# A change to a kernel

A Trainium2 kernel in Tile for eight cores. Each change is traced through the code before it is run; then its result is given, and at the end why.

## The inputs

From the reference program:

~~~python
D_MODEL = 1024
BATCH = 1
SEQ = 512
DEPTH = 2
HEAD_DIM = 64
A_HEADS = 8
A_Q_RANK = 256
A_KV_RANK = 128
A_NOPE_DIM = 64
A_ROPE_DIM = 32
A_V_DIM = 64
B_HEADS = 8
B_BRANCHES = ((128, 1), (512, 4), (2048, 16))
C_HEADS = 16
GRID_W = 64
NA_ROWS = 8
NA_COLS = 16
NA_COL_BLOCK = 16
NA_BAND = NA_COL_BLOCK + NA_COLS
D_FF = -(-8 * D_MODEL // (3 * 256)) * 256
ROPE_THETA = 10000.0
EPS = 1e-6
Q_BLOCK = 128
NEG_INF = -1e30
N_EVEN = (DEPTH + 1) // 2
N_ODD = DEPTH // 2
EVEN_IN_COLS = A_Q_RANK + A_KV_RANK + A_ROPE_DIM + 3 * B_HEADS * HEAD_DIM
EVEN_OUT_ROWS = A_HEADS * A_V_DIM + B_HEADS * HEAD_DIM
ODD_WIDTH = C_HEADS * HEAD_DIM
kernel_name = "hybrid_mla_dilated_neighbourhood_encoder"
_drawn_inputs = setup_float32
def setup_float32(seed: int = 0) -> dict:
    key = jax.random.key(0)
    ks = jax.random.split(key, 20)
    f32 = jnp.float32
    def w(k, shape, fan_in):
        return jax.random.normal(k, shape, f32) * fan_in ** -0.5
    def gain(k, shape):
        return 1.0 + 0.05 * jax.random.normal(k, shape, f32)
    return {
        "x": jax.random.normal(ks[0], (BATCH, SEQ, D_MODEL), f32),
        "ev_norm": gain(ks[1], (N_EVEN, D_MODEL)),
        "ev_w_in": w(ks[2], (N_EVEN, D_MODEL, EVEN_IN_COLS), D_MODEL),
        "ev_q_norm": gain(ks[3], (N_EVEN, A_Q_RANK)),
        "ev_w_q_up": w(ks[4], (N_EVEN, A_Q_RANK, A_HEADS * (A_NOPE_DIM + A_ROPE_DIM)), A_Q_RANK),
        "ev_kv_norm": gain(ks[5], (N_EVEN, A_KV_RANK)),
        "ev_w_kv_up": w(ks[6], (N_EVEN, A_KV_RANK, A_HEADS * (A_NOPE_DIM + A_V_DIM)), A_KV_RANK),
        "ev_w_out": w(ks[7], (N_EVEN, EVEN_OUT_ROWS, D_MODEL), EVEN_OUT_ROWS),
        "od_norm": gain(ks[8], (N_ODD, D_MODEL)),
        "od_w_qkv": w(ks[9], (N_ODD, D_MODEL, 3 * ODD_WIDTH), D_MODEL),
        "od_rpb": 0.02 * jax.random.normal(ks[10], (N_ODD, C_HEADS, 2 * NA_ROWS - 1, 2 * NA_COLS - 1), f32),
        "od_w_out": w(ks[11], (N_ODD, ODD_WIDTH, D_MODEL), ODD_WIDTH),
        "ffn_norm": gain(ks[12], (DEPTH, D_MODEL)),
        "ffn_w_gate": w(ks[13], (DEPTH, D_MODEL, D_FF), D_MODEL),
        "ffn_w_up": w(ks[14], (DEPTH, D_MODEL, D_FF), D_MODEL),
        "ffn_w_down": w(ks[15], (DEPTH, D_FF, D_MODEL), D_FF),
        "final_norm": gain(ks[16], (D_MODEL,)),
    }
def setup_float32(seed=0):
    import zlib
    import numpy as np
    out = dict(_drawn_inputs(seed))
    spreads = {}
    factors = {'ev_norm': 4.368,
     'ev_q_norm': 8.0,
     'ev_kv_norm': 6.103,
     'od_norm': 4.986,
     'od_rpb': 21.808}
    for name, (base, spread) in spreads.items():
        noise = np.random.default_rng([zlib.crc32(name.encode()), seed]).standard_normal(out[name].shape)
        drawn = base * np.exp(spread * noise) if base else spread * noise
        out[name] = __import__('jax').numpy.asarray(drawn.astype(out[name].dtype))
    for name, factor in factors.items():
        out[name] = (out[name] * factor).astype(out[name].dtype)
    return out
def setup_inputs():
    return {k: jnp.asarray(v).astype(jnp.bfloat16) for k, v in setup_float32(0).items()}
~~~

## The kernel

This version passes the check below. Parts that the changes do not touch are left out, as marked.

~~~python
import numpy as np
import ml_dtypes
import concourse.bass as bass
from concourse import mybir
BF = mybir.dt.bfloat16
F32 = mybir.dt.float32
F16 = mybir.dt.float16
AF = mybir.ActivationFunctionType
OP = mybir.AluOpType
AX = mybir.AxisListType
GROUPS = [list(range(8))]
CORES = ("core_a", "core_b", "hbm")
NEG = -1e30
EPS = 1e-6
def input_shard_spec():
    return {
        "x": (None, CORES, None),
        "ev_w_q_up": (None, None, CORES),
        "ev_w_kv_up": (None, None, CORES),
        "ev_w_out": (None, None, CORES),
        "od_norm": (None, CORES),
        "od_rpb": (None, CORES, None, None),
# ... lines 23 to 25 left out
        "ffn_w_up": (None, None, CORES),
        "ffn_w_down": (None, CORES, None),
    }
EARLY = set("xo idf gev gev32 wl g4 rtok wd rt pdf wq wkv tq dm xcol junk xT xg hT lw lat kp pks lg latT wdh wdl cr t1 t2 "
            "qs ks kl km qm m1 m2 va0 va1".split())
LATE = set("wqkv wo2 wg1 wu1 dn1 gfin qo ko vo h2 h3 hrb hr2".split())
def _bf(a):
    return np.ascontiguousarray(np.asarray(a, np.float32).astype(ml_dtypes.bfloat16))
# ... lines 34 to 36 left out
    def rope(dim):
        inv = np.float32(10000.0) ** (-np.arange(0, dim, 2, dtype=np.float32) / np.float32(dim))
        ang = t[:, None].astype(np.float32) * inv[None, :].astype(np.float32)
        return np.cos(ang), np.sin(ang)
# ... lines 41 to 43 left out
    rt = np.zeros((128, 2, 512), np.float32)
# ... lines 45 to 47 left out
    tq = np.ones((128, 512), np.float32)
# ... lines 49 to 51 left out
    rtok = np.concatenate([ca, sa], axis=1).astype(np.float32)
    dd = np.abs(pos[:, None] - t[None, :])
    mult = (dd <= 64).astype(int) + ((dd % 4 == 0) & (dd <= 256)) + (dd % 16 == 0)
# ... lines 55 to 63 left out
    dm = lv[mult].reshape(4, 128, 512).transpose(1, 0, 2)
# ... lines 65 to 67 left out
    def nb(j, lo, hi):
        qc = 16 * j + qi[:, None]
        kc = 16 * j + kcol[None, lo:hi]
        st = np.clip(qc - 8, 0, 48)
        return np.where((kc >= st) & (kc < st + 16), 0.0, NEG)
# ... lines 73 to 79 left out
    sel = np.zeros((128, 32), np.float32)
# ... lines 81 to 85 left out
def kernel(tc, ins, outs):
    nc = tc.nc
    ET = mybir.EngineType
    with tc.manual_schedule(engines={ET.PE, ET.Activation, ET.DVE, ET.Pool, ET.SP}):
        _body(tc, ins, outs)
def _body(tc, ins, outs):
# ... lines 92 to 95 left out
    with tc.sbuf_pool(name="sb", bufs=1) as P, tc.sbuf_pool(name="wk", bufs=2) as W, \
# ... lines 97 to 99 left out
        pwarm = PW.tile([128, 512], F32, name="pwarm")
        early_cm = tc.sbuf_pool(name="early", bufs=1)
        EP = early_cm.__enter__()
        late = []
        def T(shape, dt, name):
            pool = EP if name in EARLY else late[0] if name in LATE else P
            return pool.tile(shape, dt, name=name)
        def ps(shape=(128, 512), dt=F32):
            return PP.tile(list(shape), dt, name="psa")
        queue = []
        sync_dep = mybir.DependencyInfo(mybir.DependencyClass.Sync, mybir.DependencyReason.DATA)
        def load(out, src):
            queue.append((out, src))
        def feed(n, after=None):
            for out, src in queue[:n]:
                d = sp.dma_start(out=out, in_=src)
                if after is not None:
                    tc.add_manual_dep(d.ins, after.ins.name, sync_dep, reason="pace the loads")
            del queue[:n]
        win = ins["ev_w_in"][0]
        xo = T([64, 1024], BF, "xo")
# ... lines 121 to 123 left out
        ident = ident_t[:]
        gev = T([128, 8], BF, "gev")
        sp.dma_start(out=gev[:], in_=ins["ev_norm"][0].rearrange("(k p) -> p k", p=128))
        wl = T([128, 8, 416], BF, "wl")
# ... lines 128 to 131 left out
        scr = nc.dram_tensor("rpb_pad", [2, 544], BF)
        g.memset(rp[:], 0.0)
        sp.dma_start(out=rp[:, 16:16 + 465], in_=ins["od_rpb"][0].rearrange("h a b -> h (a b)"))
        pid = sp.partition_id()
        g4 = T([128, 4], BF, "g4")
        ones_t = T([128, 128], BF, "ones")
        ones = ones_t[:]
        mhalf = T([128, 2], F32, "mhalf")
# ... lines 140 to 151 left out
        def keep_warm(n):
            for i in range(n):
                pe.matmul(pwarm[:], lhsT=warm[:, 0:128], rhs=warm[:], start=True, stop=True)
# ... lines 155 to 158 left out
        idf = T([128, 128], F32, "idf")
        v.tensor_copy(idf[:], ident)
        gev32 = T([128, 8], F32, "gev32")
# ... lines 162 to 164 left out
        km = T([128, 512], F16, "km")
        qm = T([128, 512], F16, "qm")
# ... lines 167 to 170 left out
        wd = T([128, 8, 3, 64], BF, "wd")
# ... lines 172 to 176 left out
        rtok = T([64, 32], F32, "rtok")
        load(rtok[:], rtok_d[bass.ds(pid * 64, 64), :])
        rt = T([128, 2, 512], F16, "rt")
        load(rt[:], rt_d[:, :, :])
        pdf = T([128, 128], F32, "pdf")
        load(pdf[:], pd_d[:, :])
        dm = T([128, 4, 512], BF, "dm")
        load(dm[:], dm_d[:, :, :])
        wq = T([128, 2, 128], BF, "wq")
        load(wq[:, :, 0:96], ins["ev_w_q_up"][0].rearrange("(k p) n -> p k n", p=128))
        wkv = T([128, 128], BF, "wkv")
        load(wkv[:], ins["ev_w_kv_up"][0])
        tq = T([128, 512], F16, "tq")
# ... lines 190 to 207 left out
        rev, sel = cst[:, 0:128], cst[:, 128:160]
        pair = T([128, 128], F32, "pair")
        def load_ffn(l):
            wg = T([128, 8, 352], BF, f"wg{l}")
            wu = T([128, 8, 352], BF, f"wu{l}")
            dn = T([128, 3, 1024], BF, f"dn{l}")
            gi = ins["ffn_w_gate"][l].rearrange("(k p) n -> p k n", p=128)
            ui = ins["ffn_w_up"][l].rearrange("(k p) n -> p k n", p=128)
            for k in range(0, 8, 4):
                load(wg[:, k:k + 4], gi[:, k:k + 4])
                load(wu[:, k:k + 4], ui[:, k:k + 4])
            for i, (a, b) in enumerate(((0, 128), (128, 256), (256, 352))):
                load(dn[0:b - a, i], ins["ffn_w_down"][l, a:b])
            return wg, wu, dn
        ffn_w = [load_ffn(0)]
        x_all = T([128, 8, 512], BF, "x_all")
        lat_all = T([128, 4, 2, 512], F16, "lat_all")
        rs_all = T([2, 512], BF, "rs_all")
        o_all = [[T([128, 8, 256], F16, f"o_all{l}{h}") for h in range(2)] for l in range(2)]
        h_all = [[T([128, 8, 256], BF, f"h_all{l}{h}") for h in range(2)] for l in range(3)]
        ss_all = [[T([8, 256], F32, f"ss_all{l}{h}") for h in range(2)] for l in range(3)]
        rx = [T([128, 8, 256], BF, f"rx{h}") for h in range(2)]
        hres_rx = T([128, 8, 4, 16], BF, "hres_rx")
        fx = [t[:].rearrange("p r f -> p (r f)").rearrange("p (b f) -> p b f", b=2) for t in rx]
        yv = x_all[:].rearrange("p k t -> p (k t)").rearrange("p (b f) -> p b f", b=4)
        y_all = [yv[:, b] for b in range(4)]
        shared = [x_all, lat_all, rs_all] + [b for l in (o_all, h_all, ss_all) for pr in l for b in pr] + rx + [hres_rx]
        with tc.collective(replica_groups=GROUPS, shared_outs=[b[:] for b in shared], sems=48) as cc:
            free_sems = list(cc.sems)
            def xchg(dst, src, **kw):
                sem = free_sems.pop()
                dst = dst if isinstance(dst, bass.AP) else dst[:]
                inc = cc.remote_dma_broadcast_einops(dst, src, remote_sem=sem, **kw)
                cc.wait_inc(sem, inc, acquire=[dst])
            def rsq(out, ms, tmp):
                v.tensor_scalar(tmp, ms, EPS, None, OP.add)
                n, c = out.shape
                g.tensor_tensor(out, tmp, mhalf[0:n, 0:c], OP.pow)
            def split(hi, lo, f):
                s.copy(hi, f)
                v.tensor_tensor(lo, f, hi, OP.subtract)
            def by_col(a):
                return a.rearrange("p (r c) -> p c r", r=8)
            def cols(a):
                return a.rearrange("p (c r) -> p c r", r=8)
# ... lines 253 to 297 left out
            g.tensor_tensor(kp[:, 1], pk, rtok[:, 16:32].unsqueeze(1).to_broadcast([64, 2, 16]), OP.mult)
            g.tensor_tensor(lat[:, 448:464], kp[:, 0, 0], kp[:, 1, 1], OP.subtract)
            g.tensor_tensor(lat[:, 464:480], kp[:, 0, 1], kp[:, 1, 0], OP.add)
            v.tensor_scalar(lat[:, 256:384], lf[:, 256:384], st1[:, 3:4], st0[:, 2:3], OP.mult, OP.mult)
            v.tensor_scalar(lat[:, 0:256], lf[:, 0:256], st1[:, 2:3], st0[:, 2:3], OP.mult, OP.mult)
            wdh = T([128, 8, 192], F16, "wdh")
            wdv2 = wd[:].rearrange("p k t n -> p k (t n)")
            for k in range(5):
                s.activation(wdh[:, k], wdv2[:, k], AF.Copy, scale=gev32[:, k:k + 1])
            v.tensor_tensor(wdh[:, 5:8], wdv2[:, 5:8], gev[:, 5:8].unsqueeze(2).to_broadcast([128, 3, 192]), OP.mult)
            pt2 = ps((128, 4, 64))
            for k in range(4):
                pe.transpose(pt2[:, k, :], lat[:, k * 128:(k + 1) * 128], idf[0:64, 0:64])
# ... lines 311 to 315 left out
            xres = T([128, 512], BF, "xres")
            sp.dma_start(out=xres[:], in_=x_all[:, bass.ds(pid, 1), :].rearrange("p a t -> p (a t)"))
            va = [T([128, 4, 64], F16, f"va{i}") for i in range(2)]
            cr = T([128, 2, 512], F32, "cr")
            rc0 = T([128, 4], F32, "rc0")
            t1 = T([128, 512], F32, "t1")
            t2 = T([128, 512], F32, "t2")
            prs = ps()
            pe.matmul(prs[:], lhsT=ones[0:2], rhs=rs_all[:], start=True, stop=True)
            for i in (1, 0):
                v.tensor_tensor(cr[:, i], rt[:, i], prs[:], OP.mult)
            prc = ps((128, 4))
            for b in range(4):
                pe.matmul(prc[:, b:b + 1], lhsT=rs_all[:, b * 128:(b + 1) * 128], rhs=ones[0:2, 0:1], start=True, stop=True)
            pv = ps((128, 4, 64))
            halves = [slice(0, 256), slice(256, 512)]
            pq = []
            def dil_v(blocks):
                for b in blocks:
                    for k in range(8):
                        mm = pe.matmul(pv[:, b, :], lhsT=x_all[:, k, b * 128:(b + 1) * 128], rhs=wdh[:, k, 128:192],
                                       start=(k == 0), stop=(k == 7))
                return mm
            for c in halves:
                pqk = ps((128, 256))
                for k in range(8):
                    pe.matmul(pqk[:], lhsT=wdh[:, k, 0:128], rhs=x_all[:, k, c], start=(k == 0), stop=(k == 7))
                pq.append(pqk)
            for c, pqk in zip(halves, pq):
                v.tensor_tensor(t2[:, c], pqk[:], cr[:, 1, c], OP.mult)
                v.tensor_tensor(t1[:, c], pqk[:], cr[:, 0, c], OP.mult)
            for i, c in enumerate(halves):
                pr = ps((128, 256))
                pe.matmul(pr[:], lhsT=pdf[:], rhs=t2[:, c], start=True, stop=True)
# ... lines 350 to 352 left out
                v.tensor_copy(qs[0:64].rearrange("p (c r) -> p c r", r=8)[:, :, 4 * i:4 * i + 4],
                              t1[0:64, c].rearrange("p (r c) -> p c r", r=4))
            feed(11, mm)
            v.tensor_copy(rc0[:], prc[:])
            v.tensor_tensor(va[1][:], pv[:], rc0[:].unsqueeze(2).to_broadcast([128, 4, 64]), OP.mult)
            def blk(j):
                return slice((j % 2) * 128, (j % 2) * 128 + 128)
            class Unit:
                def __init__(self, score, n, po, values, done=None):
                    self.score, self.n, self.po, self.values, self.done = score, n, po, values, done
                def a(self):
                    self.p = ps()[:, 0:self.n]
                    self.score(self.p)
                def b(self):
                    self.m = A.tile([128, 2], F32, name="mx")
                    v.tensor_reduce(self.m[:, 0:1], self.p, AX.X, OP.max, negate=True)
                    self.e = A.tile([128, 512], F16, name="e")
                    s.activation(self.e[:, 0:self.n], self.p, AF.Exp, bias=self.m[:, 0:1], accum_out=self.m[:, 1:2])
                def c(self, on_act):
                    nk = self.n // 128
                    pt = ps((128, 4, 128), F16)
                    for c in range(nk):
                        pe.transpose(pt[:, c], self.e[:, c * 128:(c + 1) * 128], id16)
                    self.et = A.tile([128, 4, 128], F16, name="et")
                    if on_act:
                        s.copy(self.et[:, 0:nk], pt[:, 0:nk])
                    else:
                        v.tensor_copy(self.et[:, 0:nk], pt[:, 0:nk])
                def d(self):
                    nk = self.n // 128
                    rc = A.tile([128, 1], F32, name="rc")
                    v.reciprocal(rc[:], self.m[:, 1:2])
                    pv = PO.tile([128, 64], F32, name="po")
                    for c in range(nk):
                        pe.matmul(pv[:], lhsT=self.et[:, c], rhs=self.values(c), start=(c == 0), stop=(c == nk - 1))
                    v.tensor_scalar(self.po, pv[:], rc[:], None, OP.mult)
            def pipeline(units, extra=(), warm=0):
                extra = dict(extra)
                n = len(units)
                at = lambda t: units[t] if 0 <= t < n else None
                for t in range(n + 4):
                    if at(t - 1):
                        at(t - 1).b()
                    if at(t):
                        at(t).a()
                        keep_warm(warm)
                    elif t < n + 3:
                        keep_warm(2)
                    if at(t - 2):
                        at(t - 2).c((t - 2) % 3 != 2)
                    if at(t - 3):
                        at(t - 3).d()
                    if at(t - 4) and at(t - 4).done:
                        at(t - 4).done()
                    if t in extra:
                        extra[t]()
            def finish_o(l, j, on):
                pt = ps((128, 128), F16)
                pe.transpose(pt[:], on, id16)
                oT = A.tile([128, 128], F16, name="oT")
                s.copy(oT[:], pt[:])
                xchg(o_all[l][j // 2][:, :, blk(j)], oT[:], repeat="R p f -> S p R f")
            on0 = [T([128, 128], F16, f"on{j}") for j in range(4)]
            def dil(j):
                def score(p):
                    q = slice(j * 128, (j + 1) * 128)
                    pe.matmul(p, lhsT=qs[:, q], rhs=ks[:], start=True, stop=False)
                    pe.matmul(p, lhsT=ident, rhs=dm[:, j], start=False, stop=True)
                return Unit(score, 512, on0[j][:, 64:128], lambda c: va[1][:, c])
            def mla(j):
                def score(p):
                    q = slice(j * 128, (j + 1) * 128)
                    pe.matmul(p, lhsT=qm[:, q], rhs=km[:], start=True, stop=True)
                return Unit(score, 512, on0[j][:, 0:64], lambda c: va[0][:, c], lambda: finish_o(0, j, on0[j][:]))
            m1 = T([96, 512], F32, "m1")
            m2 = T([96, 512], F32, "m2")
            mla_p = []
            def mla_qk():
                pkm = ps()
                for i in range(2):
                    pe.matmul(pkm[0:64], lhsT=wkv[:, 0:64], rhs=lat_all[:, 2, i, :], start=(i == 0), stop=(i == 1))
                g.tensor_scalar(wq[:, :, 96:112], wq[:, :, 80:96], -1.0, None, OP.mult)
                g.tensor_copy(wq[:, :, 112:128], wq[:, :, 64:80])
                g.tensor_tensor(km[64:96], lat_all[64:96, 3, 0], lat_all[64:96, 3, 1], OP.add)
                pqm = ps()
                for k in range(2):
                    for i in range(2):
                        pe.matmul(pqm[:], lhsT=wq[:, k, :], rhs=lat_all[:, k, i, :], start=(k + i == 0), stop=(k + i == 2))
                mla_p.extend((pkm, pqm))
            def mla_q():
                pkm, pqm = mla_p
                v.tensor_tensor(m1[64:96], pqm[64:96], tq[64:96], OP.mult)
                v.tensor_tensor(m2[64:96], pqm[96:128], tq[96:128], OP.mult)
                s.copy(km[0:64], pkm[0:64])
                s.activation(cols(qm[0:64]), by_col(pqm[0:64]), AF.Copy, scale=96.0 ** -0.5)
                v.tensor_tensor(cols(qm[64:96]), by_col(m1[64:96]), by_col(m2[64:96]), OP.add)
            def mla_v():
                pvm = ps((128, 4, 64))
                for b in range(4):
                    for i in range(2):
                        pe.matmul(pvm[:, b, :], lhsT=lat_all[:, 2, i, b * 128:(b + 1) * 128], rhs=wkv[:, 64:128], start=(i == 0), stop=(i == 1))
                s.copy(va[0][:], pvm[:])
            hres = T([128, 512], F32, "hres0")
            gf32 = T([128, 4], F32, "gf32")
            def residual():
                s.copy(cols(hres[:]), by_col(xres[:]))
                v.tensor_copy(gf32[:, 0:3], gf[:, 0:3])
            squares = {}
            def send_h(l, j, hf):
                js = slice(j * 128, j * 128 + 128)
                hb = A.tile([128, 128], BF, name="hb")
                v.tensor_scalar(hb[:], hf[:, js], gf32[:, l:l + 1], None, OP.mult)
                xchg(h_all[l][j // 2][:, :, blk(j)], hb[:], repeat="R p f -> S p R f")
                if j % 2:
                    sq = W.tile([128, 256], BF, name="sq")
                    s.activation(sq[:], hf[:, j * 128 - 128:j * 128 + 128], AF.Square)
                    squares[l, j // 2] = sq
            def send_ss(l, hh):
                pss = ps((1, 256))
                pe.matmul(pss[:], lhsT=ones[:, 0:1], rhs=squares[l, hh][:], start=True, stop=True)
                sr = W.tile([1, 256], F32, name="sr")
                s.copy(sr[:], pss[:])
                xchg(ss_all[l][hh], sr[:], repeat="R p f -> S (R p) f")
            def out_proj(l, j, w, hin, hout):
                p = ps((128, 128))
                for r in range(8):
                    pe.matmul(p[:], lhsT=w[:, r, :], rhs=o_all[l][j // 2][:, r, blk(j)], start=(r == 0), stop=(r == 7))
                js = slice(j * 128, j * 128 + 128)
                v.tensor_tensor(hout[:, js], p[:], hin[:, js], OP.add)
                send_h(2 * l, j, hout)
            def rstd_row(l, hh, rcol=None):
                pc = ps((128, 2))
                for b in range(2):
                    pe.matmul(pc[:, b:b + 1], lhsT=ss_all[l][hh][:, b * 128:(b + 1) * 128], rhs=inv1k[:], start=True, stop=True)
                if rcol is None:
                    rcol = W.tile([128, 2], F32, name="rcolw")[:]
                tm = W.tile([128, 2], F32, name="tm")
                rsq(rcol, pc[:], tm[:])
                d2 = W.tile([128, 2, 128], F32 if l == 1 else BF, name=f"d2{l % 2}")
                for b in range(2):
                    v.tensor_scalar(d2[:, b], ident, rcol[:, b:b + 1], None, OP.mult)
                return d2
            def rstd_bc(l, d2):
                p = ps((128, 256))
                pe.matmul(p[:], lhsT=ones32[:] if l == 1 else ones, rhs=d2[:], start=True, stop=True)
                r = W.tile([128, 256], F32, name="rstd")
                s.copy(r[:], p[:])
                return r
            bias = T([128, 2, 896], BF, "bias")
            def build_bias(h):
                lowv = toep[:, h, 0:248].rearrange("p (k b) -> p b k", b=31)
                topv = toep[:, h, 31:279].rearrange("p (k b) -> p b k", b=31)
                for lo, b0, b1 in ((0, 0, 48), (384, 16, 48), (640, 0, 32)):
                    for src, c0, c1 in ((lowv[:, b0:31], lo, lo + (31 - b0) * 8), (topv[:, 0:b1 - 31], lo + (31 - b0) * 8, lo + (b1 - b0) * 8)):
                        g.tensor_tensor(
                            bias[:, h, c0:c1].rearrange("p (b k) -> p b k", k=8), src,
                            nm[:, c0:c1].rearrange("p (b k) -> p b k", k=8), OP.add)
            h1 = T([128, 512], F32, "h1")
            def l0_out(j):
                out_proj(0, j, wo, hres, h1)
            pipeline([dil(0), dil(1), dil(2), mla(0), mla(1), dil(3), mla(2), mla(3)],
                     {1: mla_qk, 2: mla_q, 3: mla_v, 4: lambda: build_bias(0), 7: residual, 8: lambda: build_bias(1),
                      10: lambda: l0_out(0), 11: lambda: l0_out(1)})
            early_cm.__exit__(None, None, None)
            late_cm = tc.sbuf_pool(name="late", bufs=1)
# ... lines 518 to 529 left out
            KC = ((0, 128), (128, 256), (256, 352))
            class GateUp:
                def __init__(self, l, hl, hh):
                    self.w, self.h, self.rs, self.wait = ffn_w[l], h_all[hl][hh], (hl, hh), hh == 0
                    self.act = W.tile([128, 3, 256], BF, name="act")
                def mm(self, m, t):
                    a, b = KC[m]
                    for k in range(8):
                        mm = pe.matmul(self.p[m][0:b - a, t], lhsT=self.w[t][:, k, a:b], rhs=self.h[:, k, :], start=(k == 0), stop=(k == 7))
                    return mm
                def step(self, m):
                    if m == 0:
                        self.p = {}
                    self.p[m] = ps((128, 2, 256))
                    feed(1, self.mm(m, 0))
                    late = 1 if self.wait else 0
                    if m == 0 and not self.wait:
                        d2 = rstd_row(*self.rs)
                    if m == 1 and self.wait:
                        self.r = rstd_bc(self.rs[0], self.d2)
                    feed(1, self.mm(m, 1))
                    if m == 0 and not self.wait:
                        self.r = rstd_bc(self.rs[0], d2)
                    if m == 0 and self.wait:
                        self.d2 = rstd_row(*self.rs)
                    for i in range(m + 1):
                        if m >= late and i in self.p:
                            self.evac(i)
                            del self.p[i]
                def evac(self, m):
                    n = KC[m][1] - KC[m][0]
                    p, r, act = self.p[m], self.r, self.act
                    gg = W.tile([128, 256], F32, name="gg")
                    uu = W.tile([128, 256], BF, name="uu")
                    th = W.tile([128, 256], F32, name="th")
                    v.tensor_tensor(gg[0:n], p[0:n, 0], r[0:n], OP.mult)
                    s.activation(th[0:n], gg[0:n], AF.Tanh, scale=0.5)
                    v.scalar_tensor_tensor(uu[0:n], p[0:n, 1], 0.5, r[0:n], OP.mult, OP.mult)
                    sl = W.tile([128, 256], BF, name="sl")
                    v.scalar_tensor_tensor(sl[0:n], th[0:n], 1.0, gg[0:n], OP.add, OP.mult)
                    v.tensor_tensor(act[0:n, m], sl[0:n], uu[0:n], OP.mult)
            def down(j, act):
                part = W.tile([128, 8, 128], BF, name="part")
                for m in range(0, 8, 4):
                    p = ps((128, 4, 128))
                    for t in range(4):
                        for i, (a, b) in enumerate(KC):
                            pe.matmul(p[:, t], lhsT=ffn_w[0][2][0:b - a, i, (m + t) * 128:(m + t + 1) * 128],
                                      rhs=act[0:b - a, i, blk(j)], start=(i == 0), stop=(i == 2))
                    if m == 0:
                        s.copy(part[:, m:m + 4], p[:])
                    else:
                        v.tensor_copy(part[:, m:m + 4], p[:])
                xchg(rx[j // 2][:, :, blk(j)], part[:], rearrange="R p S f -> S p R f")
            def up_stream(j):
                js = slice(j * 128, j * 128 + 128)
                p = ps((128, 128))
                for r in range(8):
                    pe.matmul(p[:], lhsT=ident, rhs=rx[j // 2][:, r, blk(j)], start=(r == 0), stop=(r == 7))
                v.tensor_tensor(h2[:, js], p[:], h1[:, js], OP.add)
                send_h(1, j, h2)
            h2 = T([128, 512], F32, "h2")
            h3 = T([128, 512], F32, "h3")
            keep_warm(2)
            l0_out(2)
            send_ss(0, 0)
            keep_warm(1)
            l0_out(3)
            keep_warm(3)
            qo = T([128, 512], F16, "qo")
            ko = T([128, 512], F16, "ko")
            vo = T([128, 4, 2, 64], F16, "vo")
            rcol = T([128, 4], F32, "rcol")
            qkp = {}
            rr = {}
            def odd_rstd(hh):
                rr[hh] = rstd_row(1, hh, rcol[:, 2 * hh:2 * hh + 2])
            def odd_bc(hh):
                rr[hh] = rstd_bc(1, rr[hh])
            def odd_qk(hh, t):
                if t == 1:
                    qkp[hh] = ps((128, 2, 256))
                for k in range(8):
                    mm = pe.matmul(qkp[hh][:, t], lhsT=wqkv[:, k, t, :], rhs=h_all[1][hh][:, k, :], start=(k == 0), stop=(k == 7))
                feed(1, mm)
            def odd_v(hh):
                pvv = qkp[hh, 2] = ps((128, 2, 128))
                for b in range(2):
                    for k in range(8):
                        mm = pe.matmul(pvv[:, b], lhsT=h_all[1][hh][:, k, b * 128:(b + 1) * 128], rhs=wqkv[:, k, 2, :],
                                       start=(k == 0), stop=(k == 7))
                feed(2, mm)
            def odd_evac(hh):
                cs = slice(hh * 256, hh * 256 + 256)
                p, pvv, r = qkp[hh], qkp[hh, 2], rr[hh]
                v.tensor_tensor(ko[:, cs], p[:, 1], r[:], OP.mult)
                v.scalar_tensor_tensor(qo[:, cs], p[:, 0], 0.125, r[:], OP.mult, OP.mult)
                for b in range(2):
                    bb = 2 * hh + b
                    s.activation(vo[:, bb, :, 0:64], pvv[:, b].rearrange("p (h d) -> p h d", h=2), AF.Copy, scale=rcol[:, bb:bb + 1])
            g0, g1 = GateUp(0, 0, 0), GateUp(0, 0, 1)
            g0.step(0)
            send_ss(0, 1)
            g0.step(1)
            g0.step(2)
            g1.step(0)
            down(0, g0.act)
            down(1, g0.act)
            g1.step(1)
            up_stream(0)
            g1.step(2)
            up_stream(1)
            keep_warm(3)
            send_ss(1, 0)
            down(2, g1.act)
            down(3, g1.act)
            odd_rstd(0)
            win_of = ((0, 2, 384), (0, 3, 0), (1, 3, 0), (2, 2, 640))
            on1 = [T([128, 128], F16, f"on1{j}") for j in range(4)]
            def nbr(j, h):
                w0, nw, bo = win_of[j]
                n = nw * 128
                def score(p):
                    hp = slice(64 * h, 64 * h + 64)
                    pe.matmul(p, lhsT=qo[hp, j * 128:(j + 1) * 128], rhs=ko[hp, w0 * 128:w0 * 128 + n], start=True, stop=False)
                    pe.matmul(p, lhsT=rev, rhs=bias[:, h, bo:bo + n], start=False, stop=True)
                return Unit(score, n, on1[j][:, 64 * h:64 * h + 64], lambda c: vo[:, w0 + c, h],
                            (lambda: finish_o(1, j, on1[j][:])) if h else None)
            odd_qk(0, 1)
            up_stream(2)
            odd_qk(0, 0)
            odd_bc(0)
            up_stream(3)
            odd_v(0)
            odd_evac(0)
            send_ss(1, 1)
            def odd_second():
                keep_warm(2)
                odd_qk(1, 1)
                odd_qk(1, 0)
                odd_rstd(1)
                odd_v(1)
                odd_bc(1)
                odd_evac(1)
            def l1_out(j):
                out_proj(1, j, wo2, h2, h3)
            units = [nbr(j, h) for j in range(4) for h in range(2)]
            pipeline(units[0:2] + [None, None] + units[2:],
                     {2: odd_second, 9: lambda: l1_out(0), 12: lambda: l1_out(1)}, warm=1)
            feed(len(queue))
            hrb = T([128, 4, 8, 16], BF, "hrb")
            keep_warm(2)
            l1_out(2)
            send_ss(2, 0)
            keep_warm(1)
            l1_out(3)
            keep_warm(3)
            g.tensor_copy(hrb[:].rearrange("p b r t -> p (b r t)"), h3[:])
            hr2 = T([128, 8, 4, 16], BF, "hr2")
            g.tensor_copy(hr2[:], hrb[:].rearrange("p b r t -> p r b t"))
            v.tensor_copy(pair[:], cst[:, 160:288])
            def down_tok(bb, act):
                b = bb % 2
                part = W.tile([128, 1024], BF, name="part1")
                for f in range(2):
                    p = ps()
                    for i, (a0, b0) in enumerate(KC):
                        pe.matmul(p[:], lhsT=act[0:b0 - a0, i, b * 128:(b + 1) * 128],
                                  rhs=ffn_w[1][2][0:b0 - a0, i, f * 512:(f + 1) * 512], start=(i == 0), stop=(i == 2))
                    if f == 0:
                        s.copy(part[:, 0:512], p[:])
                    else:
                        v.tensor_copy(part[:, 512:1024], p[:])
                xchg(fx[bb // 2][:, b], part[:], rearrange="R (S p) f -> S (R p) f")
            ov = outs[0][0].rearrange("(r b c) d -> b c r d", r=8, b=4)
            def tail(bb):
                yq = ps((128, 256))
                for q in range(4):
                    qs_ = slice(q * 256, (q + 1) * 256)
                    pe.matmul(yq[32 * q:32 * q + 32], lhsT=sel, rhs=fx[bb // 2][:, bb % 2, qs_], start=True, stop=False)
                    for r in range(2):
                        pe.matmul(yq[32 * q:32 * q + 16, r * 128:(r + 1) * 128], lhsT=hres_rx[:, 2 * q + r, bb, :],
                                  rhs=ident, start=False, stop=(r == 1))
                st = W.tile([128, 4], F32, name="st")
                jk = W.tile([128, 256], BF, name="jk")
                s.activation(jk[:], yq[:], AF.Square, scale=1.0 / 32, accum_out=st[:, 0:1])
                pm = ps((128, 1))
                pe.matmul(pm[:], lhsT=pair[:], rhs=st[:, 0:1], start=True, stop=True)
                rsq(st[:, 2:3], pm[:], st[:, 1:2])
                y = W.tile([128, 256], BF, name="y")
                v.scalar_tensor_tensor(y[:], yq[:], st[:, 2:3], gfin[:], OP.mult, OP.mult)
                sem = free_sems.pop()
                inc = 0
                for q in range(4):
                    inc += cc.remote_dma_broadcast_einops(y_all[bb][:, q * 256:(q + 1) * 256], y[32 * q:32 * q + 16], remote_sem=sem,
                                                          repeat="R p f -> S (R p) f")
                cc.wait_inc(sem, inc, acquire=[y_all[bb]])
                sp.dma_start(out=ov[bb], in_=y_all[bb])
            g0, g1 = GateUp(1, 2, 0), GateUp(1, 2, 1)
            g0.step(0)
            send_ss(2, 1)
            xchg(hres_rx, hr2[:], rearrange="R p S b t -> S p R b t")
            g0.step(1)
            g0.step(2)
            g1.step(0)
            down_tok(0, g0.act)
            down_tok(1, g0.act)
            g1.step(1)
            tail(0)
            g1.step(2)
            tail(1)
            down_tok(2, g1.act)
            down_tok(3, g1.act)
            keep_warm(4)
            tail(2)
            tail(3)
            late_cm.__exit__(None, None, None)
~~~

## The check

Each version is built for the chip and then run in the instruction-level simulator with its race detector on. The run must end, and the outputs must be finite and agree with the reference within bounds. A version can fail by a data race, a semaphore race, a deadlock, NaN or inf, wrong values, a read of memory that it has not written, or a refusal by the build. The simulator fills memory that was never written with NaN and refuses most reads of bytes that still belong to an earlier tile. Tile gives a tile its slot at its first write; tiles of one tag take their slots in the order in which the code first writes them, while other ready work may be reordered; a deadlock over slots is found when the kernel is built.

## Change 1, to the kernel above

~~~diff
--- before.py
+++ after.py
@@ -26,7 +26,7 @@
         "ffn_w_up": (None, None, CORES),
         "ffn_w_down": (None, CORES, None),
     }
-EARLY = set("xo idf gev gev32 wl g4 rtok wd rt pdf wq wkv tq dm xcol junk xT xg hT lw lat kp pks lg latT wdh wdl cr t1 t2 "
+EARLY = set("rsb xo gev gev32 wl g4 rtok wd rt pdf wq wkv tq dm xcol junk xT xg hT lw lat kp pks lg latT wdh wdl cr t1 t2 "
             "qs ks kl km qm m1 m2 va0 va1".split())
 LATE = set("wqkv wo2 wg1 wu1 dn1 gfin qo ko vo h2 h3 hrb hr2".split())
 def _bf(a):
@@ -133,6 +133,7 @@
         g.memset(rp[:], 0.0)
         sp.dma_start(out=rp[:, 16:16 + 465], in_=ins["od_rpb"][0].rearrange("h a b -> h (a b)"))
         pid = sp.partition_id()
+        pid_v = v.partition_id()
         g4 = T([128, 4], BF, "g4")
         ones_t = T([128, 128], BF, "ones")
         ones = ones_t[:]
@@ -227,11 +228,10 @@
         h_all = [[T([128, 8, 256], BF, f"h_all{l}{h}") for h in range(2)] for l in range(3)]
         ss_all = [[T([8, 256], F32, f"ss_all{l}{h}") for h in range(2)] for l in range(3)]
         rx = [T([128, 8, 256], BF, f"rx{h}") for h in range(2)]
-        hres_rx = T([128, 8, 4, 16], BF, "hres_rx")
         fx = [t[:].rearrange("p r f -> p (r f)").rearrange("p (b f) -> p b f", b=2) for t in rx]
         yv = x_all[:].rearrange("p k t -> p (k t)").rearrange("p (b f) -> p b f", b=4)
         y_all = [yv[:, b] for b in range(4)]
-        shared = [x_all, lat_all, rs_all] + [b for l in (o_all, h_all, ss_all) for pr in l for b in pr] + rx + [hres_rx]
+        shared = [x_all, lat_all, rs_all] + [b for l in (o_all, h_all, ss_all) for pr in l for b in pr] + rx
         with tc.collective(replica_groups=GROUPS, shared_outs=[b[:] for b in shared], sems=48) as cc:
             free_sems = list(cc.sems)
             def xchg(dst, src, **kw):
@@ -298,13 +298,29 @@
             g.tensor_tensor(kp[:, 1], pk, rtok[:, 16:32].unsqueeze(1).to_broadcast([64, 2, 16]), OP.mult)
             g.tensor_tensor(lat[:, 448:464], kp[:, 0, 0], kp[:, 1, 1], OP.subtract)
             g.tensor_tensor(lat[:, 464:480], kp[:, 0, 1], kp[:, 1, 0], OP.add)
+            cr = T([128, 2, 512], F32, "cr")
+            rsb = T([128, 512], F32, "rsb")
+            rc0 = T([128, 4], F32, "rc0")
+            wdh = T([128, 8, 192], F16, "wdh")
+            wdv2 = wd[:].rearrange("p k t n -> p k (t n)")
+            def fold(k0, k1):
+                v.tensor_tensor(wdh[:, k0:k1, 0:128], wdv2[:, k0:k1, 0:128],
+                                gev[:, k0:k1].unsqueeze(2).to_broadcast([128, k1 - k0, 128]), OP.mult)
+            fold(0, 4)
+            for k in range(8):
+                s.activation(wdh[:, k, 128:192], wdv2[:, k, 128:192], AF.Copy, scale=gev32[:, k:k + 1])
             v.tensor_scalar(lat[:, 256:384], lf[:, 256:384], st1[:, 3:4], st0[:, 2:3], OP.mult, OP.mult)
             v.tensor_scalar(lat[:, 0:256], lf[:, 0:256], st1[:, 2:3], st0[:, 2:3], OP.mult, OP.mult)
-            wdh = T([128, 8, 192], F16, "wdh")
-            wdv2 = wd[:].rearrange("p k t n -> p k (t n)")
-            for k in range(5):
-                s.activation(wdh[:, k], wdv2[:, k], AF.Copy, scale=gev32[:, k:k + 1])
-            v.tensor_tensor(wdh[:, 5:8], wdv2[:, 5:8], gev[:, 5:8].unsqueeze(2).to_broadcast([128, 3, 192]), OP.mult)
+            prs = ps()
+            pe.matmul(prs[:], lhsT=ones[0:2], rhs=rs_all[:], start=True, stop=True)
+            s.copy(rsb[:], prs[:])
+            g.tensor_tensor(cr[:, 1], rt[:, 1], rsb[:], OP.mult)
+            fold(4, 8)
+            halves = [slice(0, 256), slice(256, 512)]
+            pq = []
+            pqk = ps((128, 256))
+            for k in range(4):
+                pe.matmul(pqk[:], lhsT=wdh[:, k, 0:128], rhs=x_all[:, k, halves[0]], start=(k == 0), stop=False)
             pt2 = ps((128, 4, 64))
             for k in range(4):
                 pe.transpose(pt2[:, k, :], lat[:, k * 128:(k + 1) * 128], idf[0:64, 0:64])
@@ -316,34 +332,27 @@
             xres = T([128, 512], BF, "xres")
             sp.dma_start(out=xres[:], in_=x_all[:, bass.ds(pid, 1), :].rearrange("p a t -> p (a t)"))
             va = [T([128, 4, 64], F16, f"va{i}") for i in range(2)]
-            cr = T([128, 2, 512], F32, "cr")
-            rc0 = T([128, 4], F32, "rc0")
             t1 = T([128, 512], F32, "t1")
             t2 = T([128, 512], F32, "t2")
-            prs = ps()
-            pe.matmul(prs[:], lhsT=ones[0:2], rhs=rs_all[:], start=True, stop=True)
-            for i in (1, 0):
-                v.tensor_tensor(cr[:, i], rt[:, i], prs[:], OP.mult)
-            prc = ps((128, 4))
-            for b in range(4):
-                pe.matmul(prc[:, b:b + 1], lhsT=rs_all[:, b * 128:(b + 1) * 128], rhs=ones[0:2, 0:1], start=True, stop=True)
             pv = ps((128, 4, 64))
-            halves = [slice(0, 256), slice(256, 512)]
-            pq = []
             def dil_v(blocks):
                 for b in blocks:
                     for k in range(8):
                         mm = pe.matmul(pv[:, b, :], lhsT=x_all[:, k, b * 128:(b + 1) * 128], rhs=wdh[:, k, 128:192],
                                        start=(k == 0), stop=(k == 7))
                 return mm
-            for c in halves:
-                pqk = ps((128, 256))
-                for k in range(8):
-                    pe.matmul(pqk[:], lhsT=wdh[:, k, 0:128], rhs=x_all[:, k, c], start=(k == 0), stop=(k == 7))
-                pq.append(pqk)
-            for c, pqk in zip(halves, pq):
-                v.tensor_tensor(t2[:, c], pqk[:], cr[:, 1, c], OP.mult)
-                v.tensor_tensor(t1[:, c], pqk[:], cr[:, 0, c], OP.mult)
+            for k in range(4, 8):
+                pe.matmul(pqk[:], lhsT=wdh[:, k, 0:128], rhs=x_all[:, k, halves[0]], start=False, stop=(k == 7))
+            pq.append(pqk)
+            pqk = ps((128, 256))
+            for k in range(8):
+                pe.matmul(pqk[:], lhsT=wdh[:, k, 0:128], rhs=x_all[:, k, halves[1]], start=(k == 0), stop=(k == 7))
+            pq.append(pqk)
+            v.tensor_tensor(t2[:, halves[0]], pq[0][:], cr[:, 1, halves[0]], OP.mult)
+            v.tensor_tensor(cr[:, 0], rt[:, 0], rsb[:], OP.mult)
+            v.tensor_tensor(t1[:, halves[0]], pq[0][:], cr[:, 0, halves[0]], OP.mult)
+            v.tensor_tensor(t2[:, halves[1]], pq[1][:], cr[:, 1, halves[1]], OP.mult)
+            v.tensor_tensor(t1[:, halves[1]], pq[1][:], cr[:, 0, halves[1]], OP.mult)
             for i, c in enumerate(halves):
                 pr = ps((128, 256))
                 pe.matmul(pr[:], lhsT=pdf[:], rhs=t2[:, c], start=True, stop=True)
@@ -353,6 +362,9 @@
                 v.tensor_copy(qs[0:64].rearrange("p (c r) -> p c r", r=8)[:, :, 4 * i:4 * i + 4],
                               t1[0:64, c].rearrange("p (r c) -> p c r", r=4))
             feed(11, mm)
+            prc = ps((128, 4))
+            for b in range(4):
+                pe.matmul(prc[:, b:b + 1], lhsT=rs_all[:, b * 128:(b + 1) * 128], rhs=ones[0:2, 0:1], start=True, stop=True)
             v.tensor_copy(rc0[:], prc[:])
             v.tensor_tensor(va[1][:], pv[:], rc0[:].unsqueeze(2).to_broadcast([128, 4, 64]), OP.mult)
             def blk(j):
@@ -427,25 +439,27 @@
             m1 = T([96, 512], F32, "m1")
             m2 = T([96, 512], F32, "m2")
             mla_p = []
-            def mla_qk():
-                pkm = ps()
-                for i in range(2):
-                    pe.matmul(pkm[0:64], lhsT=wkv[:, 0:64], rhs=lat_all[:, 2, i, :], start=(i == 0), stop=(i == 1))
-                g.tensor_scalar(wq[:, :, 96:112], wq[:, :, 80:96], -1.0, None, OP.mult)
-                g.tensor_copy(wq[:, :, 112:128], wq[:, :, 64:80])
-                g.tensor_tensor(km[64:96], lat_all[64:96, 3, 0], lat_all[64:96, 3, 1], OP.add)
+            g.tensor_scalar(wq[:, :, 96:112], wq[:, :, 80:96], -1.0, None, OP.mult)
+            g.tensor_copy(wq[:, :, 112:128], wq[:, :, 64:80])
+            def mla_q():
                 pqm = ps()
                 for k in range(2):
                     for i in range(2):
                         pe.matmul(pqm[:], lhsT=wq[:, k, :], rhs=lat_all[:, k, i, :], start=(k + i == 0), stop=(k + i == 2))
-                mla_p.extend((pkm, pqm))
-            def mla_q():
-                pkm, pqm = mla_p
+                mla_p.append(pqm)
+            def mla_k():
+                pqm = mla_p[0]
                 v.tensor_tensor(m1[64:96], pqm[64:96], tq[64:96], OP.mult)
                 v.tensor_tensor(m2[64:96], pqm[96:128], tq[96:128], OP.mult)
+                pkm = ps()
+                for i in range(2):
+                    pe.matmul(pkm[0:64], lhsT=wkv[:, 0:64], rhs=lat_all[:, 2, i, :], start=(i == 0), stop=(i == 1))
+                g.tensor_tensor(km[64:96], lat_all[64:96, 3, 0], lat_all[64:96, 3, 1], OP.add)
+                s.activation(cols(qm[0:64]), by_col(pqm[0:64]), AF.Copy, scale=96.0 ** -0.5)
                 s.copy(km[0:64], pkm[0:64])
-                s.activation(cols(qm[0:64]), by_col(pqm[0:64]), AF.Copy, scale=96.0 ** -0.5)
+            def mla_rot():
                 v.tensor_tensor(cols(qm[64:96]), by_col(m1[64:96]), by_col(m2[64:96]), OP.add)
+                mla_v()
             def mla_v():
                 pvm = ps((128, 4, 64))
                 for b in range(4):
@@ -511,7 +525,7 @@
             def l0_out(j):
                 out_proj(0, j, wo, hres, h1)
             pipeline([dil(0), dil(1), dil(2), mla(0), mla(1), dil(3), mla(2), mla(3)],
-                     {1: mla_qk, 2: mla_q, 3: mla_v, 4: lambda: build_bias(0), 7: residual, 8: lambda: build_bias(1),
+                     {0: mla_q, 1: mla_k, 2: mla_rot, 4: lambda: build_bias(0), 7: residual, 8: lambda: build_bias(1),
                       10: lambda: l0_out(0), 11: lambda: l0_out(1)})
             early_cm.__exit__(None, None, None)
             late_cm = tc.sbuf_pool(name="late", bufs=1)
@@ -530,32 +544,26 @@
             KC = ((0, 128), (128, 256), (256, 352))
             class GateUp:
                 def __init__(self, l, hl, hh):
-                    self.w, self.h, self.rs, self.wait = ffn_w[l], h_all[hl][hh], (hl, hh), hh == 0
+                    self.w, self.h, self.rs, self.p = ffn_w[l], h_all[hl][hh], (hl, hh), {}
                     self.act = W.tile([128, 3, 256], BF, name="act")
                 def mm(self, m, t):
                     a, b = KC[m]
                     for k in range(8):
                         mm = pe.matmul(self.p[m][0:b - a, t], lhsT=self.w[t][:, k, a:b], rhs=self.h[:, k, :], start=(k == 0), stop=(k == 7))
                     return mm
-                def step(self, m):
-                    if m == 0:
-                        self.p = {}
+                def rstd(self):
+                    self.d2 = rstd_row(*self.rs)
+                def bc(self):
+                    self.r = rstd_bc(self.rs[0], self.d2)
+                def gate(self, m):
                     self.p[m] = ps((128, 2, 256))
                     feed(1, self.mm(m, 0))
-                    late = 1 if self.wait else 0
-                    if m == 0 and not self.wait:
-                        d2 = rstd_row(*self.rs)
-                    if m == 1 and self.wait:
-                        self.r = rstd_bc(self.rs[0], self.d2)
+                def up(self, m):
                     feed(1, self.mm(m, 1))
-                    if m == 0 and not self.wait:
-                        self.r = rstd_bc(self.rs[0], d2)
-                    if m == 0 and self.wait:
-                        self.d2 = rstd_row(*self.rs)
-                    for i in range(m + 1):
-                        if m >= late and i in self.p:
-                            self.evac(i)
-                            del self.p[i]
+                def step(self, m):
+                    self.gate(m)
+                    self.up(m)
+                    self.evac(m)
                 def evac(self, m):
                     n = KC[m][1] - KC[m][0]
                     p, r, act = self.p[m], self.r, self.act
@@ -593,9 +601,6 @@
             keep_warm(2)
             l0_out(2)
             send_ss(0, 0)
-            keep_warm(1)
-            l0_out(3)
-            keep_warm(3)
             qo = T([128, 512], F16, "qo")
             ko = T([128, 512], F16, "ko")
             vo = T([128, 4, 2, 64], F16, "vo")
@@ -627,21 +632,33 @@
                 for b in range(2):
                     bb = 2 * hh + b
                     s.activation(vo[:, bb, :, 0:64], pvv[:, b].rearrange("p (h d) -> p h d", h=2), AF.Copy, scale=rcol[:, bb:bb + 1])
+            keep_warm(2)
             g0, g1 = GateUp(0, 0, 0), GateUp(0, 0, 1)
-            g0.step(0)
+            g0.gate(0)
+            l0_out(3)
+            g0.up(0)
+            g0.rstd()
             send_ss(0, 1)
-            g0.step(1)
-            g0.step(2)
+            g0.gate(1)
+            g0.bc()
+            g0.evac(0)
+            g0.up(1)
+            g0.evac(1)
+            g1.rstd()
+            g0.gate(2)
+            g0.up(2)
+            g1.bc()
+            g0.evac(2)
             g1.step(0)
             down(0, g0.act)
             down(1, g0.act)
             g1.step(1)
+            g1.step(2)
             up_stream(0)
-            g1.step(2)
             up_stream(1)
-            keep_warm(3)
+            keep_warm(1)
+            down(2, g1.act)
             send_ss(1, 0)
-            down(2, g1.act)
             down(3, g1.act)
             odd_rstd(0)
             win_of = ((0, 2, 384), (0, 3, 0), (1, 3, 0), (2, 2, 640))
@@ -657,17 +674,17 @@
                             (lambda: finish_o(1, j, on1[j][:])) if h else None)
             odd_qk(0, 1)
             up_stream(2)
+            up_stream(3)
             odd_qk(0, 0)
+            send_ss(1, 1)
             odd_bc(0)
-            up_stream(3)
             odd_v(0)
             odd_evac(0)
-            send_ss(1, 1)
             def odd_second():
-                keep_warm(2)
+                keep_warm(1)
                 odd_qk(1, 1)
+                odd_rstd(1)
                 odd_qk(1, 0)
-                odd_rstd(1)
                 odd_v(1)
                 odd_bc(1)
                 odd_evac(1)
@@ -677,17 +694,12 @@
             pipeline(units[0:2] + [None, None] + units[2:],
                      {2: odd_second, 9: lambda: l1_out(0), 12: lambda: l1_out(1)}, warm=1)
             feed(len(queue))
-            hrb = T([128, 4, 8, 16], BF, "hrb")
-            keep_warm(2)
-            l1_out(2)
-            send_ss(2, 0)
-            keep_warm(1)
-            l1_out(3)
-            keep_warm(3)
-            g.tensor_copy(hrb[:].rearrange("p b r t -> p (b r t)"), h3[:])
-            hr2 = T([128, 8, 4, 16], BF, "hr2")
-            g.tensor_copy(hr2[:], hrb[:].rearrange("p b r t -> p r b t"))
             v.tensor_copy(pair[:], cst[:, 160:288])
+            hT3 = [T([128, 128], F32, f"hT3{j}") for j in range(4)]
+            def by_token(j):
+                pt = ps((128, 128))
+                pe.transpose(pt[:], h3[:, j * 128:j * 128 + 128], idf[:])
+                s.copy(hT3[j][:], pt[:])
             def down_tok(bb, act):
                 b = bb % 2
                 part = W.tile([128, 1024], BF, name="part1")
@@ -700,19 +712,22 @@
                         s.copy(part[:, 0:512], p[:])
                     else:
                         v.tensor_copy(part[:, 512:1024], p[:])
+                own = part[:, bass.ds(pid_v * 128, 128)]
+                v.tensor_tensor(own, own, hT3[bb][:], OP.add)
                 xchg(fx[bb // 2][:, b], part[:], rearrange="R (S p) f -> S (R p) f")
             ov = outs[0][0].rearrange("(r b c) d -> b c r d", r=8, b=4)
+            tails = {}
             def tail(bb):
                 yq = ps((128, 256))
                 for q in range(4):
                     qs_ = slice(q * 256, (q + 1) * 256)
-                    pe.matmul(yq[32 * q:32 * q + 32], lhsT=sel, rhs=fx[bb // 2][:, bb % 2, qs_], start=True, stop=False)
-                    for r in range(2):
-                        pe.matmul(yq[32 * q:32 * q + 16, r * 128:(r + 1) * 128], lhsT=hres_rx[:, 2 * q + r, bb, :],
-                                  rhs=ident, start=False, stop=(r == 1))
+                    pe.matmul(yq[32 * q:32 * q + 32], lhsT=sel, rhs=fx[bb // 2][:, bb % 2, qs_], start=True, stop=True)
                 st = W.tile([128, 4], F32, name="st")
                 jk = W.tile([128, 256], BF, name="jk")
                 s.activation(jk[:], yq[:], AF.Square, scale=1.0 / 32, accum_out=st[:, 0:1])
+                tails[bb] = yq, st
+            def tail_out(bb):
+                yq, st = tails[bb]
                 pm = ps((128, 1))
                 pe.matmul(pm[:], lhsT=pair[:], rhs=st[:, 0:1], start=True, stop=True)
                 rsq(st[:, 2:3], pm[:], st[:, 1:2])
@@ -726,21 +741,40 @@
                 cc.wait_inc(sem, inc, acquire=[y_all[bb]])
                 sp.dma_start(out=ov[bb], in_=y_all[bb])
             g0, g1 = GateUp(1, 2, 0), GateUp(1, 2, 1)
-            g0.step(0)
+            g0.gate(0)
+            l1_out(3)
+            g0.up(0)
+            g0.rstd()
             send_ss(2, 1)
-            xchg(hres_rx, hr2[:], rearrange="R p S b t -> S p R b t")
-            g0.step(1)
-            g0.step(2)
+            g0.gate(1)
+            g0.bc()
+            g0.evac(0)
+            g0.up(1)
+            g0.evac(1)
+            g1.rstd()
+            g0.gate(2)
+            g0.up(2)
+            g1.bc()
+            g0.evac(2)
             g1.step(0)
+            by_token(0)
+            by_token(1)
             down_tok(0, g0.act)
             down_tok(1, g0.act)
             g1.step(1)
+            by_token(2)
+            by_token(3)
+            g1.step(2)
             tail(0)
-            g1.step(2)
+            keep_warm(1)
+            down_tok(2, g1.act)
+            tail_out(0)
             tail(1)
-            down_tok(2, g1.act)
             down_tok(3, g1.act)
-            keep_warm(4)
+            tail_out(1)
+            keep_warm(2)
             tail(2)
+            tail_out(2)
             tail(3)
+            tail_out(3)
             late_cm.__exit__(None, None, None)
~~~

### Trace

1. The diff in order, by what each hunk touches.
 - `EARLY`: `idf` leaves (so goes to `P`), `rsb` enters.
 - `pid_v = v.partition_id()` is added.
 - `hres_rx` leaves the tiles and `shared`.
 - `cr`, `rc0`, `wdh` move up and `rsb` is new. `fold` and eight activations fill `wdh`. `prs` goes through `rsb`. Half of the first `pqk` group is issued before the transposes.
 - The remaining `pqk` matmuls and the `t1`/`t2` products are re-ordered; `prc` moves after `feed(11, mm)`.
 - `mla_qk/mla_q/mla_v` become `mla_q/mla_k/mla_rot` at ticks 0, 1, 2.
 - `GateUp.step` is split into `gate`, `up`, `rstd`, `bc`, `evac`.
 - Layer 0: `l0_out(3)` goes between `g0.gate(0)` and `g0.up(0)`; `send_ss(0, 1)`, `up_stream` and `send_ss(1, ...)` shift.
 - After the second pipeline, ten lines leave, from `hrb` to the `hr2` copy. `hT3` and `by_token` are new.
 - `down_tok` adds `hT3[bb]` into a register-addressed slice of `part`; `tail` is split and loses the `hres_rx` matmuls.
 - The last block is re-ordered around `l1_out(3)`.

2. `idf` pool. `by_token` reads `idf[:]` after `early_cm.__exit__`. With the name out of `EARLY` and not in `LATE`, `T` returns `P`, which stays open. `v.tensor_copy(idf[:], ident)` wrote it. `P` gains 512 bytes for `idf` and four times 512 for `hT3`, and loses 1024 for `hres_rx`; the growth is 1536 bytes per partition, and the pool total cannot be formed. This place closes.

3. `wdh` coverage. `fold(0, 4)` and `fold(4, 8)` write columns 0:128 of k 0..7; the loop `for k in range(8)` writes 128:192 for k 0, 3, 7 and the rest. All 192 columns are filled. First `pqk` group: k = 0 has `start=True`, k = 1..3 `start=False`, k = 4..6 neither, k = 7 `stop=True`. Could the transposes into `pt2` disturb the open group? The PSUM page of the Trainium skill says that `first_mm` clears one bank on the written quadrants. Each `ps()` tile is padded to a bank of its own while live, so `pt2` clears another bank. The group survives.

4. GpSimd and PSUM. `g.tensor_tensor(cr[:, 1], rt[:, 1], rsb[:], OP.mult)` reads three SBUF tiles, `rsb` being written by `s.copy(rsb[:], prs[:])`. ScalarE may read PSUM, and no PSUM operand reaches GpSimd. `cr[:, 0]` is written on VectorE before the first `t1` product. Both halves of `cr` have a writer ahead of their readers.

5. MLA. The `wq` columns 96:128 are written before the pipeline; `pqm` at tick 0 reads them. At tick 1 `m1`, `m2`, `km` and `qm[0:64]` are written; at tick 2 `qm[64:96]` and `va[0]`. The first `mla` unit is index 3, whose `a` runs at tick 3. All its operands are ready by program order.

6. Layer 0 outputs. In the first pipeline `l0_out(0)` and `l0_out(1)` run at ticks 10 and 11; `l0_out(2)` and `send_ss(0, 0)` remain after `keep_warm(2)`; `l0_out(3)` stands after `g0.gate(0)`. That is j = 0, 1, 2, 3, with `send_ss(0, 0)` before `g0.rstd()` and `send_ss(0, 1)` before `g1.rstd()`. `g0` reads only `h_all[0][0]`, filled by j = 0 and 1. `self.r` of `g0` is made by `bc` before `evac(0)`. This layer is complete.

7. Layer 1 through the odd block: `up_stream` 0..3 all remain, `send_ss(1, 0)` follows j = 1, and `send_ss(1, 1)` follows `up_stream(3)`. Each precedes its `odd_rstd`. Nothing is missing there.

8. Do the layer-1 outputs have the same four calls? The second pipeline keeps `9: lambda: l1_out(0), 12: lambda: l1_out(1)`. The removed block holds `l1_out(2)`, `send_ss(2, 0)` and `l1_out(3)`. The added lines hold `l1_out(3)` after `g0.gate(0)`; `send_ss(2, 1)` stays. No added line holds `l1_out(2)`, and none holds `send_ss(2, 0)`. Hunk `-677,17 +694,12` leaves three context lines, then `v.tensor_copy(pair[:], cst[:, 160:288])`, with nothing unprinted between.

9. What depends on `l1_out(2)`? `out_proj` writes `hout[:, js]`, for j = 2 `h3[:, 256:384]`. The three remaining calls write 0:128, 128:256 and 384:512. `h3` is a late tile, so columns 256:384 have no writer. In `send_h(4, 3, h3)` the line `s.activation(sq[:], hf[:, j * 128 - 128:j * 128 + 128], AF.Square)` reads 256:512. Half of that, 128 columns or 512 bytes per partition, is memory that this tile never wrote. These bytes lie in the late pool, opened after the early pool closed, so they may still belong to an early tile; if not, they hold the NaN fill.

10. `send_ss(2, 0)` is the sole sender for `ss_all[2][0]`, through `xchg(ss_all[l][hh], ...)`. `g0.rstd()` calls `rstd_row(2, 0)`, whose matmul takes `lhsT=ss_all[2][0][:, ...]`: `[8, 256]` bytes that no broadcast on any core fills. No wait is left on that semaphore either, since the increment and `cc.wait_inc` are both inside the absent `xchg`. So there is no hang. The read goes ahead on unwritten bytes.

11. A third dependant: `h_all[2][1][:, :, 0:128]` is filled only by the `send_h` of j = 2. `g1.step(0)` multiplies by `self.h[:, k, :]`, 256 columns, the first 128 unwritten. `by_token(2)` also transposes `h3[:, 256:384]`. The values would be NaN or an early tile's bytes wherever the simulator let the reads through.

12. The remaining new access: `part[:, bass.ds(pid_v * 128, 128)]` on VectorE, pid 0 giving 0:128 and pid 7 giving 896:1024, within `part`. `hT3[bb]` is written by `by_token(bb)` before `down_tok(bb)`, for 0/1 and 2/3. The fp32 transpose writes fp32 PSUM with an fp32 identity. In `tail` each quarter is now one complete group, `start=True, stop=True`. `tails[bb]` keeps `yq`, which `tail_out` reads. The bufs of `PP` are left out. No fault is shown here.

13. Weighing. The missing `l1_out(2)` and `send_ss(2, 0)` are certain on every schedule and every core. The first met in program order is the `Square` over `h3[:, 256:384]`, followed closely by the `ss_all[2][0]` matmul. Both are reads of bytes with no writer; NaN in the output would be only their later consequence. Expected: the run is stopped at a read of unwritten or foreign memory.

Verdict before the run: it reads memory that it has not written, or goes out of bounds (chance of passing: 2 in 100).

### Result

The version read memory that it had not written, or went out of bounds.

~~~text
concourse.bass_interp.WorkerFailure: Worker process crashed during simulation: 1 (exit code 1), 2 (exit code 1), 3 (exit code 1), 4 (exit code 1), 5 (exit code 1), 6 (exit code 1), 7 (exit code 1), 8 (exit code 1)
Worker 1 raised RuntimeError: Attempt to read data for sbuf tensor h3_726 (id: 142) accessed memory that's potentially conflicting with
- xg_244 (line 106, id: 66)
- hT_248 (line 106, id: 67)
~~~

## Trying a fix

Step 9 found it: the refused tensor `h3_726` is `h3`, whose columns 256:384 nobody wrote, and `xg_244` and `hT_248` are early tiles still owning bytes there. The patch restores `l1_out(2)` and, for step 10, `send_ss(2, 0)`, both before `g0.gate(0)`.

~~~diff
--- before.py
+++ after.py
@@ -695,4 +695,6 @@
                      {2: odd_second, 9: lambda: l1_out(0), 12: lambda: l1_out(1)}, warm=1)
             feed(len(queue))
+            l1_out(2)
+            send_ss(2, 0)
             v.tensor_copy(pair[:], cst[:, 160:288])
             hT3 = [T([128, 128], F32, f"hT3{j}") for j in range(4)]
~~~

With `l1_out(2)` the four calls write all 512 columns of `h3` and fill `h_all[2][1][:, :, 0:128]`; `send_ss(2, 0)` fills `ss_all[2][0]` before `g0.rstd()`. The order then matches layer 0, which ran past this point. Two exchange semaphores come back, against one dropped with `hres_rx`. The untried part is the tail: the `pid_v` slice of `part`, the `hT3` residual and the two-part `tail`, where a race or a wrong value could still show. Chance of passing: 88 in 100.

The patched version passed the check.

The run confirms that the two calls cure the fault; the patched version was not run on a chip. They restore missing work and add no needless order, and they keep the rest of the change: the split `tail`, `hT3` in place of `hres_rx`, and `l1_out(3)` behind `g0.gate(0)`. No other printed place needs mending. The run did not test the two calls apart, so it does not show what `send_ss(2, 0)` does alone.

## Why change 1 failed

The rule comes from the check: most reads of bytes that still belong to an earlier tile are refused, whatever later use the value has. Before the change, `l1_out(2)` and `send_ss(2, 0)` stood between the second pipeline and `l1_out(3)`, so each block of `h3` had its writer before the `Square` over two blocks. By the code a run on a chip would give wrong values too (not run): stale bytes would pass into the norms, the FFN and the output.

The trace in hindsight. The forecast was right. Step 8 decided it, by setting the removed calls against the added ones; step 9 followed the gap to the `Square` over `h3[:, 256:512]`. The message names the tensor and not the instruction, so the `Square` as the refused read is likely, since `by_token(2)` reads the same columns later.

Step 9 is false in "`send_h(4, 3, h3)`": `out_proj` calls `send_h(2 * l, j, hout)` with l = 1, so the call is `send_h(2, 3, h3)`. The ranges in that step stand. Step 4 is false in "reads three SBUF tiles": that line reads two, `rt` and `rsb`, and writes the third, `cr`; that no PSUM operand reaches GpSimd there still holds.

The result settles step 9's open alternative in favour of foreign bytes. The patched version also fills the two buffers of steps 10 and 11. Step 12 left the bufs of `PP` open as not printed; the patched version keeps the split tail and passes.

To carry over. When a change moves per-block calls such as `l1_out(j)` and `send_ss(l, hh)` out of a removed block, list every index before and after, and check that each column range and each exchanged buffer that is still read keeps its writer.
